# A change to a kernel

A Trainium2 kernel in Tile for eight cores. Each change is traced through the code before it is run; then its result is given, and at the end why.

## The inputs

From the reference program:

~~~python
D_MODEL = 1024
BATCH = 1
SEQ = 512
DEPTH = 1
HEAD_DIM = 64
D_MIX = D_MODEL
SWA_WIDTH = D_MIX // 2
MOBA_WIDTH = D_MIX - SWA_WIDTH
SWA_Q_HEADS = SWA_WIDTH // HEAD_DIM
SWA_KV_HEADS = 2
SWA_KV_WIDTH = SWA_KV_HEADS * HEAD_DIM
MOBA_HEADS = MOBA_WIDTH // HEAD_DIM
N_HEADS_TOTAL = SWA_Q_HEADS + MOBA_HEADS
WINDOW = 128
SWA_BLOCK = 128
MOBA_BLOCK = 256
MOBA_TOPK = 3
MOBA_QCHUNK = 32
NUM_BUCKETS = 32
MAX_DISTANCE = 1024
PLE_DIM = 256
RMS_EPS = 1e-6
IN_SPLITS = (SWA_WIDTH, SWA_KV_WIDTH, SWA_KV_WIDTH, SWA_WIDTH,
             MOBA_WIDTH, MOBA_WIDTH, MOBA_WIDTH, MOBA_WIDTH)
IN_COLS = sum(IN_SPLITS)
kernel_name = "hybrid_swa_sink_moba_t5bias_ple"
_drawn_inputs = setup_float32
def setup_float32(seed: int = 0) -> dict:
    key = jax.random.key(0)
    ks = jax.random.split(key, 12)
    f32 = jnp.float32
    return {
        "x": jax.random.normal(ks[0], (BATCH, SEQ, D_MODEL), f32),
        "p": jax.random.normal(ks[1], (DEPTH, BATCH, SEQ, PLE_DIM), f32),
        "norm_in": 1.0 + 0.02 * jax.random.normal(ks[2], (DEPTH, D_MODEL), f32),
        "w_in": jax.random.normal(ks[3], (DEPTH, D_MODEL, IN_COLS), f32) * D_MODEL ** -0.5,
        "sinks": 0.5 * jax.random.normal(ks[4], (DEPTH, SWA_Q_HEADS), f32),
        "rel_bias": 0.5 * jax.random.normal(ks[5], (NUM_BUCKETS, N_HEADS_TOTAL), f32),
        "w_out": jax.random.normal(ks[6], (DEPTH, D_MIX, D_MODEL), f32) * D_MIX ** -0.5,
        "ple_norm": 1.0 + 0.02 * jax.random.normal(ks[7], (DEPTH, D_MODEL), f32),
        "w_ple_gate": jax.random.normal(ks[8], (DEPTH, D_MODEL, D_MODEL), f32) * D_MODEL ** -0.5,
        "w_ple_proj": jax.random.normal(ks[9], (DEPTH, PLE_DIM, D_MODEL), f32) * (0.5 * PLE_DIM ** -0.5),
        "final_norm": 1.0 + 0.02 * jax.random.normal(ks[10], (D_MODEL,), f32),
    }
def setup_float32(seed=0):
    import zlib
    import numpy as np
    out = dict(_drawn_inputs(seed))
    spreads = {}
    factors = {'norm_in': 8.0,
     'sinks': 54.619,
     'ple_norm': 64.0,
     'final_norm': 8.539,
     'p': 7.411,
     'w_ple_gate': 8.0,
     'w_ple_proj': 7.444}
    for name, (base, spread) in spreads.items():
        noise = np.random.default_rng([zlib.crc32(name.encode()), seed]).standard_normal(out[name].shape)
        drawn = base * np.exp(spread * noise) if base else spread * noise
        out[name] = __import__('jax').numpy.asarray(drawn.astype(out[name].dtype))
    for name, factor in factors.items():
        out[name] = (out[name] * factor).astype(out[name].dtype)
    return out
def setup_inputs():
    return {k: jnp.asarray(v).astype(jnp.bfloat16) for k, v in setup_float32(0).items()}
~~~

## The kernel

This version passes the check below.

~~~python
import math
from contextlib import ExitStack
import numpy as np
import ml_dtypes
import concourse.bass as bass
import concourse.tile as tile
from concourse import mybir
from concourse.kernels.custom_comms.operand import get_peer_info
from concourse.libnrt import PhysicalAddress, logical_to_physical_core_id
F32 = mybir.dt.float32
BF = mybir.dt.bfloat16
F16 = mybir.dt.float16
F32R = mybir.dt.float32r
ALU = mybir.AluOpType
ACTF = mybir.ActivationFunctionType
AX = mybir.AxisListType
GROUPS = [list(range(8))]
NEG = -1.0e30
EPS = 1e-6
MS = 1.0 / 64.0
def input_shard_spec():
    return {}
def _bucket(d):
    n = max(int(d), 0)
    if n < 16:
        return n
    v = np.float32(np.log(np.float32(n) / np.float32(16))) / np.float32(math.log(1024 / 16)) * np.float32(16)
    return min(16 + int(v), 31)
def _onehots():
    oh = np.zeros((33, 1024), np.float32)
    for y in range(640):
        d = 511 - y
        if d >= 0:
            oh[_bucket(d), y] = 1.0
        else:
            oh[32, y] = NEG
    for y in range(384):
        d = 255 - y
        if 0 <= d < 128:
            oh[_bucket(d), 640 + y] = 1.0
        else:
            oh[32, 640 + y] = NEG
    return oh.astype(ml_dtypes.bfloat16)
def kernel(tc, ins, outs):
    nc = tc.nc
    x = ins["x"][0]
    p = ins["p"][0][0]
    w_in = ins["w_in"][0]
    w_out = ins["w_out"][0]
    w_gate = ins["w_ple_gate"][0]
    w_proj = ins["w_ple_proj"][0]
    out = outs[0][0]
    oh_d = nc.inline_tensor(_onehots(), "bias_onehot")
    rv_d = nc.dram_tensor("rv_scratch", [1024], BF)
    engs = {mybir.EngineType.PE, mybir.EngineType.Activation, mybir.EngineType.DVE,
            mybir.EngineType.Pool, mybir.EngineType.SP}
    with (
        tc.sbuf_pool(name="sb", bufs=1) as sb,
        tc.sbuf_pool(name="att", bufs=1) as att,
        tc.psum_pool(name="ps", bufs=1) as ps,
        tc.manual_schedule(engines=engs),
        ExitStack() as stack,
    ):
        def bank(i, shape, dt, name):
            return ps.tile(shape, dt, name=name, tag="b%d" % i)
        def warm(b_, n_, w=512):
            w_ = bank(b_, [128, 512], F32, "wrm")
            for _ in range(n_):
                nc.tensor.matmul(w_[:, 0:w], zt[:, 0:128], zt[:, 0:w], start=True, stop=True)
        def hold(dma, after):
            tc.add_manual_dep(dma.ins, after.ins.name, mybir.DependencyInfo(mybir.DependencyClass.Sync, mybir.DependencyReason.DATA), reason="keep the DMA engines free for the exchange")
        tab = sb.tile([33, 16], BF, name="tab")
        nc.vector.memset(tab[:], 1.0)
        zt = sb.tile([128, 512], BF, name="zt")
        nc.vector.memset(zt[:], 0.0)
        tl = sb.tile([128, 1], F32, name="tl")
        nc.scalar.activation(tl[:], zt[:, 0:1], ACTF.Exp)
        nc.scalar.dma_start(out=tab[0:32, :], in_=ins["rel_bias"][:, :])
        oh = sb.tile([33, 1024], BF, name="oh")
        nc.scalar.dma_start(out=oh[:], in_=oh_d[:, :])
        cst = sb.tile([128, 256], BF, name="cst")
        nc.gpsimd.memset(cst[:], 1.0)
        nc.gpsimd.affine_select(out=cst[:, 0:128], in_=cst[:, 0:128], compare_op=ALU.is_equal, fill=0.0, base=0, pattern=[[-1, 128]], channel_multiplier=1)
        gg = sb.tile([16, 128], BF, name="gg")
        nc.gpsimd.dma_start(out=gg[0:8, :], in_=ins["norm_in"][0].rearrange("(k p) -> k p", p=128))
        nc.gpsimd.dma_start(out=gg[8:16, :], in_=ins["ple_norm"][0].rearrange("(k p) -> k p", p=128))
        xs = sb.tile([128, 4, 1024], BF, name="xs")
        for t in range(4):
            nc.sync.dma_start(out=xs[:, t, :], in_=x[t * 128:(t + 1) * 128, :])
        pid = nc.sync.partition_id()
        warm(7, 6)
        ident = cst[:, 0:128]
        anti = cst[:, 128:256]
        pidg = nc.gpsimd.partition_id()
        tc2 = sb.tile([33, 2], BF, name="tc2")
        nc.gpsimd.tensor_copy(out=tc2[:].rearrange("p (s o) -> p s o", o=1),
                              in_=tab[:].rearrange("p (s h) -> p s h", s=2)[:, :, bass.ds(pidg, 1)])
        id32 = sb.tile([128, 128], F32, name="id32")
        nc.gpsimd.tensor_copy(out=id32[:], in_=ident)
        id16 = sb.tile([128, 128], F16, name="id16")
        nc.gpsimd.tensor_copy(out=id16[:], in_=ident)
        nc.gpsimd.affine_select(out=anti, in_=anti, compare_op=ALU.is_equal, fill=0.0, base=-127, pattern=[[1, 128]], channel_multiplier=1)
        mhalf = sb.tile([128, 4], F32, name="mhalf")
        nc.gpsimd.memset(mhalf[:], -0.5)
        sel = sb.tile([4, 4, 128], F32R, name="sel")
        nc.gpsimd.tensor_copy(out=sel[:], in_=ident[0:4, 0:4].unsqueeze(2).broadcast_to([4, 4, 128]))
        idm = sb.tile([128, 32], BF, name="idm")
        nc.gpsimd.tensor_scalar(out=idm[:], in0=cst[:, bass.ds((pidg % 4) * 32, 32)], scalar1=MS, scalar2=None, op0=ALU.mult)
        sink = sb.tile([128, 8], BF, name="sink")
        nc.gpsimd.dma_start(out=sink[:], in_=ins["sinks"][0:1, :].broadcast_to([128, 8]))
        mA = [sb.tile([128, 8, 32], F16, name="mA%d" % c) for c in range(2)]
        ev = [sb.tile([128, 2, 1024], BF, name="ev%d" % c) for c in range(2)]
        cc = stack.enter_context(tc.collective(replica_groups=GROUPS, shared_outs=[t[:] for t in mA + ev], sems=7))
        W = sb.tile([128, 8, 8, 64], BF, name="W")
        SEG = [(0, 1), (1280, 1), (512, 4), (1792, 1), (768, 1), (2816, 1), (640, 4), (2304, 1)]
        def load_w(s):
            o, dv = SEG[s]
            h = pid if dv == 1 else pid // 4
            nc.sync.dma_start(
                out=W[:, :, s, :],
                in_=w_in[:, o:o + 512 // dv].rearrange("(k p) c -> p k c", p=128)[:, :, bass.ds(h * 64, 64)],
            )
        TB = sb.tile([128, 512], BF, name="TB")
        TS = sb.tile([128, 256], BF, name="TS")
        BB = sb.tile([128, 512], BF, name="BB")
        BS = sb.tile([128, 256], BF, name="BS")
        za = [sb.tile([128, 257], F32, name="za%d" % i) for i in range(4)]
        nsk = sb.tile([128, 1], F32, name="nsk")
        rvc = sb.tile([128, 8], F32, name="rvc")
        rv = sb.tile([8, 128], BF, name="rv")
        wo = sb.tile([128, 8, 1024], BF, name="wo")
        wg = sb.tile([128, 8, 1024], BF, name="wg")
        wp = sb.tile([128, 2, 1024], BF, name="wp")
        pm = sb.tile([32, 2, 256], BF, name="pm")
        fn = sb.tile([128, 256], BF, name="fn")
        xm = sb.tile([128, 2, 1024], BF, name="xm")
        gn = sb.tile([128, 256], BF, name="gn")
        xg = sb.tile([128, 8, 512], F16, name="xg")
        ss = sb.tile([128, 5], F32, name="ss")
        sqj = sb.tile([128, 1024], BF, name="sqj")
        sqj2 = sb.tile([128, 1024], BF, name="sqj2")
        rm = sb.tile([128, 4], F32, name="rm")
        r1 = sb.tile([128, 4], F32, name="r1")
        rh = sb.tile([128, 4], F32, name="rh")
        rg = sb.tile([128, 4], F32, name="rg")
        rT = sb.tile([4, 128], F32R, name="rT")
        rbc = sb.tile([128, 512], F32, name="rbc")
        gf = sb.tile([128, 16], F32, name="gf")
        xt = [bank(k, [128, 2, 512], BF, "xt%d" % k) for k in range(4)]
        def xpose(t, ks=range(8)):
            for k in ks:
                nc.tensor.transpose(xt[k // 2][:, k % 2, t * 128:(t + 1) * 128], xs[:, t, k * 128:(k + 1) * 128], ident)
        def sq_act(t, c0, c1, o):
            nc.scalar.activation(sqj[:, c0:c1], xs[:, t, c0:c1], ACTF.Square, accum_out=ss[:, o:o + 1])
        def sq_dve(t, c0, c1, o):
            nc.vector.scalar_tensor_tensor(
                out=sqj2[:, c0:c1], in0=xs[:, t, c0:c1], scalar=1.0, in1=xs[:, t, c0:c1],
                op0=ALU.mult, op1=ALU.mult, accum_out=ss[:, o:o + 1])
        xpose(0)
        sq_dve(0, 0, 1024, 0)
        sq_act(1, 0, 1024, 1)
        rvp = bank(6, [128, 8], F32, "rvp")
        for j in range(8):
            h = 1 if j < 5 else 0
            nc.tensor.matmul(rvp[:, j:j + 1], oh[:, j * 128:(j + 1) * 128], tc2[:, h:h + 1], start=(j == 0), stop=True, skip_group_check=True)
        gps = bank(4, [128, 16], BF, "gps")
        nc.tensor.transpose(gps[:], gg[:], ident[0:16, 0:16])
        nc.vector.tensor_copy(out=rvc[:], in_=rvp[:])
        nc.vector.tensor_copy(out=gf[:], in_=gps[:])
        xpose(1, range(0, 4))
        rvt = bank(5, [8, 128], F32, "rvt")
        nc.tensor.transpose(rvt[:], rvc[:], id32[:])
        nc.vector.tensor_copy(out=rv[:], in_=rvt[:])
        xpose(1, range(4, 8))
        xpose(2)
        sq_act(2, 0, 1024, 2)
        xpose(3)
        sq_dve(3, 0, 512, 3)
        sq_act(3, 512, 1024, 4)
        warm(7, 3)
        KO = [0, 2, 1, 3, 4, 6, 5, 7]
        for n_, k in enumerate(KO):
            src = xt[k // 2][:, k % 2, :]
            if k in (0, 1, 6):
                nc.scalar.activation(xg[:, k, :], src, ACTF.Copy, scale=gf[:, k:k + 1])
            else:
                nc.vector.tensor_scalar(out=xg[:, k, :], in0=src, scalar1=gf[:, k:k + 1], scalar2=None, op0=ALU.mult)
            if n_ == 1:
                nc.vector.tensor_tensor(out=ss[:, 3:4], in0=ss[:, 3:4], in1=ss[:, 4:5], op=ALU.add)
                nc.vector.tensor_scalar(out=rm[:], in0=ss[:, 0:4], scalar1=1.0 / 1024, scalar2=EPS, op0=ALU.mult, op1=ALU.add)
                nc.gpsimd.tensor_tensor(out=r1[:], in0=rm[:], in1=mhalf[:], op=ALU.pow)
                nc.gpsimd.tensor_scalar(out=nsk[:], in0=sink[:, bass.ds(pidg, 1)], scalar1=-1.0, scalar2=None, op0=ALU.mult)
                for i in range(4):
                    nc.gpsimd.tensor_copy(out=za[i][:, 256:257], in_=nsk[:])
        for s in range(4):
            load_w(s)
        nc.sync.dma_start(out=rv_d[:].rearrange("(a b) -> a b", a=8), in_=rv[:])
        load_w(4)
        rva = rv_d[:]
        load_w(5)
        nc.sync.dma_start(out=TB[:], in_=bass.AP(rva.tensor, 0, [[1, 128], [1, 512]]))
        nc.sync.dma_start(out=TS[:], in_=bass.AP(rva.tensor, 640, [[1, 128], [1, 256]]))
        for s in range(6, 8):
            load_w(s)
        big = []
        for k in range(0, 8, 2):
            for h in range(2):
                big.append(nc.sync.dma_start(
                    out=wo[h * 64:(h + 1) * 64, k:k + 2],
                    in_=w_out[h * 512 + k * 64:h * 512 + (k + 2) * 64, :].rearrange("(s p) n -> p s n", p=64),
                ))
        for dst, src, kn in ((wg, w_gate, 8), (wp, w_proj, 2)):
            for k in range(kn):
                for h in range(2):
                    big.append(nc.sync.dma_start(out=dst[:, k, h * 512:(h + 1) * 512], in_=src[k * 128:(k + 1) * 128, h * 512:(h + 1) * 512]))
        for n in range(4, len(big)):
            hold(big[n], big[n - (4 if n < 8 else 6)])
        qT = sb.tile([128, 512], F16, name="qT")
        kT = sb.tile([128, 512], F16, name="kT")
        qps = bank(7, [128, 512], F32, "qps")
        kps = [bank(5, [128, 256], F32, "kps0"), bank(6, [128, 256], F32, "kps1")]
        rbp = bank(0, [128, 512], F32, "rbp")
        for k in KO:
            nc.tensor.matmul(qps[:], W[:, k, 0:2, :].rearrange("p a b -> p (a b)"), xg[:, k, :], start=(k == KO[0]), stop=(k == KO[-1]))
            if k == KO[-3]:
                rtp = bank(4, [4, 128], F32, "rtp")
                nc.tensor.transpose(rtp[:], r1[:], id32[:])
        nc.vector.tensor_copy(out=rT[:], in_=rtp[:])
        def k_proj(c, ks):
            for k in ks:
                nc.tensor.matmul(kps[c][:], W[:, k, 2:4, :].rearrange("p a b -> p (a b)"), xg[:, k, c * 256:(c + 1) * 256], start=(k == KO[0]), stop=(k == KO[-1]))
        k_proj(0, KO[:2])
        for t in range(4):
            nc.tensor.matmul(rbp[:, t * 128:(t + 1) * 128], sel[:, t, :], rT[:], start=True, stop=True)
        k_proj(0, KO[2:])
        bsp = bank(4, [128, 256], F32, "bsp")
        nc.tensor.matmul(bsp[:], anti, TS[:], start=True, stop=True)
        bbp = bank(1, [128, 512], F32, "bbp")
        nc.tensor.matmul(bbp[:], anti, TB[:], start=True, stop=True)
        for c in range(2):
            nc.scalar.copy(rbc[:, c * 256:(c + 1) * 256], rbp[:, c * 256:(c + 1) * 256])
        nc.scalar.activation(BS[:], bsp[:], ACTF.Copy, scale=-1.0)
        nc.scalar.activation(BB[:], bbp[:], ACTF.Copy, scale=-1.0)
        nc.vector.tensor_scalar(out=rh[:], in0=r1[:], scalar1=0.5 * MS, scalar2=None, op0=ALU.mult)
        nc.vector.tensor_scalar(out=rg[:], in0=r1[:], scalar1=0.5, scalar2=None, op0=ALU.mult)
        f1 = sb.tile([128, 32], F32, name="f1")
        fold = sb.tile([128, 4, 32], F32, name="fold")
        nc.vector.tensor_reduce(f1[:], ident.rearrange("p (b m) -> p m b", m=32), axis=AX.X, op=ALU.add)
        nc.gpsimd.dma_start(out=pm[:], in_=p.rearrange("(c n) f -> n c f", c=2)[bass.ds(pidg * 32, 32)])
        for t_, v_ in ((gn, ins["ple_norm"][0]), (fn, ins["final_norm"])):
            for q in range(4):
                nc.gpsimd.dma_start(out=t_[q * 32:(q + 1) * 32, :], in_=v_[q * 256:(q + 1) * 256].unsqueeze(0).broadcast_to([32, 256]))
        for c in range(2):
            nc.gpsimd.tensor_copy(out=xm[:, c:c + 1, :], in_=xs[:, bass.ds(pidg // 4 + 2 * c, 1), :])
        nc.gpsimd.tensor_copy(out=fold[:], in_=f1[:].unsqueeze(1).broadcast_to([128, 4, 32]))
        def evac_q(c):
            cs = slice(c * 256, (c + 1) * 256)
            nc.vector.scalar_tensor_tensor(out=qT[:, cs], in0=qps[:, cs], scalar=-0.125, in1=rbc[:, cs], op0=ALU.mult, op1=ALU.mult)
        def evac_k(c):
            cs = slice(c * 256, (c + 1) * 256)
            nc.vector.tensor_tensor(out=kT[:, cs], in0=kps[c][:], in1=rbc[:, cs], op=ALU.mult)
        v = sb.tile([128, 4, 128], F16, name="v")
        th = sb.tile([128, 4, 128], F32, name="th")
        sg = sb.tile([128, 4, 128], F32, name="sg")
        vgp = {}
        def proj(c, s, tl_=(0, 1)):
            if 0 in tl_:
                vgp[c, s] = bank(3 if (c, s) == (1, 4) else s // 2 - 2, [128, 2, 128], F32, "vg%d%d" % (c, s))
            for t in tl_:
                for k in range(8):
                    nc.tensor.matmul(
                        vgp[c, s][:, t, :], xg[:, k, (2 * c + t) * 128:(2 * c + t + 1) * 128],
                        W[:, k, s:s + 2, :].rearrange("p a b -> p (a b)"),
                        start=(k == 0 and t == 0), stop=(k == 7), skip_group_check=True,
                    )
        def half(c):
            return slice(2 * c, 2 * c + 2)
        def v_evac(c):
            nc.vector.tensor_tensor(out=v[:, half(c)], in0=vgp[c, 6][:], in1=rh[:, half(c)].unsqueeze(2).broadcast_to([128, 2, 128]), op=ALU.mult)
        def g_tanh(c):
            for t in range(2):
                nc.scalar.activation(th[:, 2 * c + t], vgp[c, 4][:, t, :], ACTF.Tanh, scale=rg[:, 2 * c + t:2 * c + t + 1])
        def g_silu(c):
            nc.vector.scalar_tensor_tensor(out=sg[:, half(c)], in0=th[:, half(c)], scalar=1.0, in1=vgp[c, 4][:], op0=ALU.add, op1=ALU.mult)
        mixT = [sb.tile([128, 256], F16, name="mixT%d" % c) for c in range(2)]
        st = {}
        def lo_(i):
            return 0 if i else 128
        def scores(i):
            n = 128 * (i + 1)
            lo = lo_(i)
            Sa = bank(2 + 2 * (i % 2), [128, 256], F32, "Sa%d" % i)
            Sb = bank(3 + 2 * (i % 2), [128, 512], F32, "Sb%d" % i)
            nc.tensor.matmul(Sa[:, lo:256], qT[0:64, i * 128:(i + 1) * 128], kT[0:64, 128 * (i - 1) + lo:128 * (i + 1)], start=True, stop=True)
            nc.tensor.matmul(Sb[:, 0:n], qT[64:128, i * 128:(i + 1) * 128], kT[64:128, 0:n], start=True, stop=True)
            st[i] = dict(Sa=Sa, Sb=Sb)
            st[i]["nm"] = att.tile([128, 2], F32, name="nm%d" % i)
            st[i]["sums"] = att.tile([128, 2], F32, name="sums%d" % i)
        def max_a(i):
            lo = lo_(i)
            nc.vector.tensor_tensor_reduce(out=za[i][:, lo:256], in0=st[i]["Sa"][:, lo:256], in1=BS[:, lo:256],
                                           scale=1.0, scalar=nsk[:], op0=ALU.add, op1=ALU.min, accum_out=st[i]["nm"][:, 0:1])
        def max_b(i):
            n = 128 * (i + 1)
            st[i]["zb"] = att.tile([128, 512], F32, name="zb%d" % i)
            nc.vector.tensor_tensor_reduce(out=st[i]["zb"][:, 0:n], in0=st[i]["Sb"][:, 0:n], in1=BB[:, 512 - n:512],
                                           scale=1.0, scalar=3.0e38, op0=ALU.add, op1=ALU.min, accum_out=st[i]["nm"][:, 1:2])
        def exp_a(i):
            d, lo = st[i], lo_(i)
            d["Pa"] = att.tile([128, 257], F16, name="Pa%d" % i)
            nc.scalar.activation(d["Pa"][:, lo:257], za[i][:, lo:257], ACTF.Exp, bias=d["nm"][:, 0:1], scale=-1.0, accum_out=d["sums"][:, 0:1])
        def exp_b(i):
            d, n = st[i], 128 * (i + 1)
            d["Pb"] = att.tile([128, 512], F16, name="Pb%d" % i)
            nc.scalar.activation(d["Pb"][:, 0:n], d["zb"][:, 0:n], ACTF.Exp, bias=d["nm"][:, 1:2], scale=-1.0, accum_out=d["sums"][:, 1:2])
        def ptrans(i):
            d = st[i]
            j0 = 0 if i else 1
            PT = bank((6, 7, 2, 4)[i], [128, 6, 128], F16, "PT%d" % i)
            d["PT"] = PT
            if i == 3:
                d["PT2"] = bank(5, [128, 3, 128], F16, "PTx")
            for j in range(j0, 2):
                nc.tensor.transpose(PT[:, j, :], d["Pa"][:, j * 128:(j + 1) * 128], id16[:])
            for j in range(i + 1):
                o = d["PT2"][:, j - 1, :] if i == 3 and j > 0 else PT[:, 2 + j, :]
                nc.tensor.transpose(o, d["Pb"][:, j * 128:(j + 1) * 128], id16[:])
        def pt_copy(i, act=False):
            d = st[i]
            j0, PT = (0 if i else 1), d["PT"]
            d["PTs"] = att.tile([128, 6, 128], F16, name="PTs%d" % i)
            if i == 3:
                nc.scalar.copy(d["PTs"][:, 0:3, :], PT[:, 0:3, :])
                nc.vector.tensor_copy(out=d["PTs"][:, 3:6, :], in_=d["PT2"][:])
            elif act:
                nc.scalar.copy(d["PTs"][:, j0:3 + i, :], PT[:, j0:3 + i, :])
            else:
                nc.vector.tensor_copy(out=d["PTs"][:, j0:3 + i, :], in_=PT[:, j0:3 + i, :])
        def recip(i):
            d = st[i]
            d["rs"] = att.tile([128, 2], F32, name="rs%d" % i)
            nc.vector.reciprocal(out=d["rs"][:], in_=d["sums"][:])
        def scale_r(i):
            st[i]["rq"] = att.tile([128, 2], F32, name="rq%d" % i)
            nc.gpsimd.tensor_tensor(out=st[i]["rq"][:], in0=st[i]["rs"][:], in1=r1[:, i:i + 1].broadcast_to([128, 2]), op=ALU.mult)
        def scale_gate(i, eng=nc.gpsimd):
            c = i // 2
            if i % 2 == 0:
                st["sgr", c] = att.tile([128, 4, 64], F32, name="sgr%d" % c)
            h = 2 * (i % 2)
            eng.tensor_tensor(
                out=st["sgr", c][:, h:h + 2, :], in0=sg[:, i, :].rearrange("p (s d) -> p s d", s=2),
                in1=st[i]["rq"][:].unsqueeze(2).broadcast_to([128, 2, 64]), op=ALU.mult)
        def pv(i):
            d, c = st[i], i // 2
            PTs = d["PTs"]
            j0 = 0 if i else 1
            if i % 2 == 0:
                st["O", c] = bank(6 + c, [128, 4, 64], F32, "O%d" % c)
            O = st["O", c]
            h = 2 * (i % 2)
            for j in range(j0, 2):
                nc.tensor.matmul(O[:, h, :], PTs[:, j, :], v[:, i - 1 + j, 0:64], start=(j == j0), stop=(j == 1), skip_group_check=True)
            for j in range(i + 1):
                nc.tensor.matmul(O[:, h + 1, :], PTs[:, 2 + j, :], v[:, j, 64:128], start=(j == 0), stop=(j == i), skip_group_check=True)
        def mix_(c):
            st["mix", c] = att.tile([128, 256], F16, name="mix%d" % c)
            nc.vector.tensor_tensor(out=st["mix", c][:].rearrange("p (s d) -> p s d", s=4), in0=st["O", c][:], in1=st["sgr", c][:], op=ALU.mult)
        def mtrans(c):
            mT = bank(6, [128, 256], F16, "mT%d" % c)
            for i in range(2):
                nc.tensor.transpose(mT[:, i * 128:(i + 1) * 128], st["mix", c][:, i * 128:(i + 1) * 128], id16[:])
            if c == 0:
                nc.scalar.copy(mixT[c][:], mT[:])
            else:
                nc.vector.tensor_copy(out=mixT[c][:], in_=mT[:])
        yb = [sb.tile([128, 256], BF, name="yb%d" % c) for c in range(2)]
        pmT = sb.tile([128, 2, 2, 32], BF, name="pmT")
        s2 = {}
        def ple_t():
            pT2 = bank(2, [128, 2, 2, 32], BF, "pT2")
            for c in range(2):
                for k in range(2):
                    nc.tensor.transpose(pT2[:, c, k, :], pm[:, c, k * 128:(k + 1) * 128], ident[0:32, 0:32])
            nc.vector.tensor_copy(out=pmT[:], in_=pT2[:])
        def ple_mm(c):
            s2["pp", c] = bank(2 + c, [128, 256], F32, "pp%d" % c)
            for k in range(2):
                for q in range(4):
                    nc.tensor.matmul(s2["pp", c][q * 32:(q + 1) * 32, :], pmT[:, c, k, :], wp[:, k, q * 256:(q + 1) * 256],
                                     start=(k == 0), stop=(k == 1))
        def out_x(c):
            px = bank(4 + c, [128, 256], F32, "px%d" % c)
            for q in range(4):
                nc.tensor.matmul(px[q * 32:(q + 1) * 32, :], idm[:], xm[:, c, q * 256:(q + 1) * 256], start=True, stop=False)
            s2[c] = dict(px=px)
        def out_mm(c):
            px = s2[c]["px"]
            for s in range(8):
                for q in range(4):
                    nc.tensor.matmul(px[q * 32:(q + 1) * 32, :], mA[c][:, s, :], wo[:, s, q * 256:(q + 1) * 256], start=False, stop=(s == 7))
        def out_ev(c):
            px = s2[c]["px"]
            x1h = att.tile([128, 256], F16, name="x1h%d" % c)
            nc.vector.tensor_tensor(out=x1h[:], in0=px[:], in1=gn[:], op=ALU.mult)
            sq2 = att.tile([128, 2], F32, name="sq2%d" % c)
            junk = att.tile([128, 256], BF, name="junk%d" % c)
            nc.scalar.activation(junk[:], px[:], ACTF.Square, accum_out=sq2[:, 0:1])
            s2[c].update(sq2=sq2, junk=junk, x1h=x1h)
        def norm_t(c):
            d = s2[c]
            x1p = bank(3, [128, 2, 128], F16, "x1p%d" % c)
            for j in range(2):
                nc.tensor.transpose(x1p[:, j, :], d["x1h"][:, j * 128:(j + 1) * 128], id16[:])
            d["x1T"] = att.tile([128, 2, 4, 32], F16, name="x1T%d" % c)
            nc.vector.tensor_copy(out=d["x1T"][:], in_=x1p[:].rearrange("p j (q r) -> p j q r", q=4))
        def norm_r(c):
            d = s2[c]
            fp = bank(c, [128, 1], F32, "fpa%d" % c)
            nc.tensor.matmul(fp[:], fold[:].rearrange("p a b -> p (a b)"), d["sq2"][:, 0:1], start=True, stop=True)
            rm2 = att.tile([128, 1], F32, name="rm2%d" % c)
            nc.vector.tensor_scalar(out=rm2[:], in0=fp[:], scalar1=4.0 / 1024, scalar2=EPS / 1024, op0=ALU.mult, op1=ALU.add)
            d["r2"] = att.tile([128, 1], F32, name="r2%d" % c)
            nc.gpsimd.tensor_tensor(out=d["r2"][:], in0=rm2[:], in1=mhalf[:, 0:1], op=ALU.pow)
        def gate(c, ks):
            d = s2[c]
            if ks[0] == 0:
                d["pg"] = bank(6 + c, [128, 256], F32, "pg%d" % c)
            for k in ks:
                for q in range(4):
                    nc.tensor.matmul(d["pg"][q * 32:(q + 1) * 32, :], d["x1T"][:, k % 2, k // 2, :], wg[:, k, q * 256:(q + 1) * 256], start=(k == 0), stop=(k == 7))
        def gate_tanh(c):
            d = s2[c]
            d["tg"] = att.tile([128, 256], F32, name="tg%d" % c)
            nc.scalar.activation(d["tg"][:], d["pg"][:], ACTF.Tanh, scale=d["r2"][:])
        def fin_u(c):
            d = s2[c]
            d["u"] = att.tile([128, 256], F32, name="u%d" % c)
            nc.vector.scalar_tensor_tensor(out=d["u"][:], in0=d["tg"][:], scalar=1.0, in1=s2["pp", c][:], op0=ALU.add, op1=ALU.mult)
        def fin_y(c):
            d = s2[c]
            d["y"] = att.tile([128, 256], F32, name="y%d" % c)
            nc.vector.scalar_tensor_tensor(out=d["y"][:], in0=d["u"][:], scalar=0.5 * MS, in1=d["px"][:], op0=ALU.mult, op1=ALU.add)
            nc.scalar.activation(d["junk"][:], d["y"][:], ACTF.Square, accum_out=d["sq2"][:, 1:2])
        def fin_f(c, eng):
            d = s2[c]
            d["yf"] = att.tile([128, 256], F32, name="yf%d" % c)
            eng.tensor_tensor(out=d["yf"][:], in0=d["y"][:], in1=fn[:], op=ALU.mult)
        def fin_r(c):
            d = s2[c]
            fq = bank(c, [128, 1], F32, "fpb%d" % c)
            nc.tensor.matmul(fq[:], fold[:].rearrange("p a b -> p (a b)"), d["sq2"][:, 1:2], start=True, stop=True)
            rm3 = att.tile([128, 1], F32, name="rm3%d" % c)
            nc.vector.tensor_scalar(out=rm3[:], in0=fq[:], scalar1=4.0 / 4096, scalar2=EPS / 4096, op0=ALU.mult, op1=ALU.add)
            d["r3"] = att.tile([128, 1], F32, name="r3%d" % c)
            nc.gpsimd.tensor_tensor(out=d["r3"][:], in0=rm3[:], in1=mhalf[:, 0:1], op=ALU.pow)
        def fin_o(c):
            d = s2[c]
            nc.vector.tensor_scalar(out=yb[c][:], in0=d["yf"][:], scalar1=d["r3"][:], scalar2=None, op0=ALU.mult)
        def place(arm, r):
            lg = arm.logical - arm.logical % 8 + r
            return PhysicalAddress.from_phys(logical_to_physical_core_id(lg, arm.node_id_4), node_id=arm.node_id_4)
        def link(arm, r):
            return get_peer_info(place(arm, r), place(arm, 0))
        def to_root(arm, cc, c):
            r = arm.logical % 8
            to = link(arm, r)
            sem = cc.sems[2 + 2 * c + r // 4].sem
            row = r % 4 * 32
            cc.remote_dma_fused([bass.RemoteDMATransfer(dma_engine_mask=to.peer_dma_mask, pieces=[
                ([bass.Src(yb[c][q * 32:(q + 1) * 32, :])],
                 [bass.Dst(ev[c][row:row + 32, r // 4, q * 256:(q + 1) * 256], rid=to.peer_routing_id, pnc=to.peer_pid, write_sem=sem)])
                for q in range(4)])], local_sem=cc.sems[6])
        def engines(arm, r):
            return bin(link(arm, r).peer_dma_mask).count("1")
        ov = out.rearrange("(c h r) f -> c h r f", c=2, h=2)
        evac_q(0)
        evac_k(0)
        scores(0)
        scores(1)
        k_proj(1, KO)
        for i in range(2):
            max_a(i)
            exp_a(i)
            max_b(i)
            exp_b(i)
        evac_q(1)
        evac_k(1)
        proj(0, 4)
        g_tanh(0)
        proj(0, 6)
        ptrans(0)
        pt_copy(0)
        scores(2)
        max_a(2)
        exp_a(2)
        ptrans(1)
        v_evac(0)
        max_b(2)
        exp_b(2)
        scores(3)
        max_a(3)
        exp_a(3)
        max_b(3)
        exp_b(3)
        pt_copy(1)
        proj(1, 6)
        recip(0)
        recip(1)
        scale_r(0)
        scale_r(1)
        g_silu(0)
        scale_gate(0)
        scale_gate(1)
        proj(1, 4)
        g_tanh(1)
        ptrans(2)
        recip(2)
        scale_r(2)
        v_evac(1)
        pv(0)
        pv(1)
        pt_copy(2, act=True)
        recip(3)
        scale_r(3)
        ptrans(3)
        g_silu(1)
        scale_gate(2)
        pt_copy(3)
        mix_(0)
        scale_gate(3, nc.vector)
        pv(2)
        pv(3)
        mtrans(0)
        cc.remote_dma_broadcast_einops(mA[0][:], mixT[0][:], remote_sem=cc.sems[0], rearrange="R p (S t) -> S p R t")
        mix_(1)
        ple_t()
        mtrans(1)
        cc.remote_dma_broadcast_einops(mA[1][:], mixT[1][:], remote_sem=cc.sems[1], rearrange="R p (S t) -> S p R t")
        out_x(0)
        out_x(1)
        cc.wait_inc(cc.sems[0], 16, acquire=[mA[0][:]])
        out_mm(0)
        out_ev(0)
        cc.wait_inc(cc.sems[1], 16, acquire=[mA[1][:]])
        out_mm(1)
        norm_t(0)
        out_ev(1)
        norm_r(0)
        gate(0, range(3))
        norm_t(1)
        gate(0, range(3, 8))
        gate_tanh(0)
        norm_r(1)
        ple_mm(0)
        gate(1, range(8))
        gate_tanh(1)
        ple_mm(1)
        fin_u(0)
        fin_y(0)
        fin_u(1)
        fin_y(1)
        fin_f(0, nc.gpsimd)
        fin_r(0)
        fin_f(1, nc.vector)
        fin_o(0)
        for arm in tc.SwitchCoreId([mybir.EngineType.Pool], n=256):
            to_root(arm, cc, 0)
        fin_r(1)
        fin_o(1)
        for arm in tc.SwitchCoreId([mybir.EngineType.Pool, mybir.EngineType.SP, mybir.EngineType.Activation], n=256):
            to_root(arm, cc, 1)
            if arm.logical % 8 == 0:
                for c in range(2):
                    for h in range(2):
                        cc.wait_inc(cc.sems[2 + 2 * c + h], sum(engines(arm, h * 4 + r) for r in range(4)), acquire=[ev[c][:, h, :]])
                        (nc.sync, nc.scalar)[h].dma_start(out=ov[c][h], in_=ev[c][:, h, :])
            cc.wait_inc(cc.sems[6], 2 * engines(arm, arm.logical % 8), acquire_for_writing=[yb[0][:], yb[1][:]], block_collective=True)
~~~

## The check

Each version is built for the chip and then run in the instruction-level simulator with its race detector on. The run must end, and the outputs must be finite and agree with the reference within bounds. A version can fail by a data race, a semaphore race, a deadlock, NaN or inf, wrong values, a read of memory that it has not written, or a refusal by the build. The simulator fills memory that was never written with NaN and refuses most reads of bytes that still belong to an earlier tile. Tile gives a tile its slot at its first write; tiles of one tag take their slots in the order in which the code first writes them, while other ready work may be reordered; a deadlock over slots is found when the kernel is built. The race detector takes semaphore waits and drains, with what follows from them, as order. Queue order serves between TensorE's matmuls and transposes, except in the row-tile case below; on another engine it does not order a compute instruction's write after an earlier compute instruction's read, whatever the distance. It also counts as data races, when nothing orders them, two engines on one PSUM bank and 32-partition quadrant, reads included; two matmuls from different row tiles of one tiling mode into one bank and quadrant; and two Pool instructions in which different Q7 cores both read or both write the same 16 partitions, the cores being counted from each operand's start partition. A wait on an engine's compute instruction covers its earlier compute instructions. Most reads of SBUF or PSUM bytes last written under another tensor's name are refused, padding included.

## Change 1, to the kernel above

~~~diff
--- before.py
+++ after.py
@@ -132,9 +132,12 @@
         wg = sb.tile([128, 8, 1024], BF, name="wg")
         wp = sb.tile([128, 2, 1024], BF, name="wp")
         pm = sb.tile([32, 2, 256], BF, name="pm")
-        fn = sb.tile([128, 256], BF, name="fn")
+        gfr = sb.tile([4, 2, 256], BF, name="gfr")
+        sel4 = sb.tile([4, 4, 32], BF, name="sel4")
+        gfn = sb.tile([128, 2, 256], BF, name="gfn")
+        gn = gfn[:, 0, :]
+        fn = gfn[:, 1, :]
         xm = sb.tile([128, 2, 1024], BF, name="xm")
-        gn = sb.tile([128, 256], BF, name="gn")
         xg = sb.tile([128, 8, 512], F16, name="xg")
         ss = sb.tile([128, 5], F32, name="ss")
         sqj = sb.tile([128, 1024], BF, name="sqj")
@@ -197,11 +200,11 @@
         nc.sync.dma_start(out=rv_d[:].rearrange("(a b) -> a b", a=8), in_=rv[:])
         load_w(4)
         rva = rv_d[:]
-        load_w(5)
+        for s in range(5, 7):
+            load_w(s)
+        nc.sync.dma_start(out=TS[:], in_=bass.AP(rva.tensor, 640, [[1, 128], [1, 256]]))
         nc.sync.dma_start(out=TB[:], in_=bass.AP(rva.tensor, 0, [[1, 128], [1, 512]]))
-        nc.sync.dma_start(out=TS[:], in_=bass.AP(rva.tensor, 640, [[1, 128], [1, 256]]))
-        for s in range(6, 8):
-            load_w(s)
+        load_w(7)
         big = []
         for k in range(0, 8, 2):
             for h in range(2):
@@ -247,9 +250,9 @@
         fold = sb.tile([128, 4, 32], F32, name="fold")
         nc.vector.tensor_reduce(f1[:], ident.rearrange("p (b m) -> p m b", m=32), axis=AX.X, op=ALU.add)
         nc.gpsimd.dma_start(out=pm[:], in_=p.rearrange("(c n) f -> n c f", c=2)[bass.ds(pidg * 32, 32)])
-        for t_, v_ in ((gn, ins["ple_norm"][0]), (fn, ins["final_norm"])):
-            for q in range(4):
-                nc.gpsimd.dma_start(out=t_[q * 32:(q + 1) * 32, :], in_=v_[q * 256:(q + 1) * 256].unsqueeze(0).broadcast_to([32, 256]))
+        nc.gpsimd.tensor_copy(out=sel4[:], in_=ident[0:4, 0:4].unsqueeze(2).broadcast_to([4, 4, 32]))
+        for t_, v_ in ((0, ins["ple_norm"][0]), (1, ins["final_norm"])):
+            nc.gpsimd.dma_start(out=gfr[:, t_, :], in_=v_.rearrange("(q f) -> q f", q=4))
         for c in range(2):
             nc.gpsimd.tensor_copy(out=xm[:, c:c + 1, :], in_=xs[:, bass.ds(pidg // 4 + 2 * c, 1), :])
         nc.gpsimd.tensor_copy(out=fold[:], in_=f1[:].unsqueeze(1).broadcast_to([128, 4, 32]))
@@ -265,7 +268,7 @@
         vgp = {}
         def proj(c, s, tl_=(0, 1)):
             if 0 in tl_:
-                vgp[c, s] = bank(3 if (c, s) == (1, 4) else s // 2 - 2, [128, 2, 128], F32, "vg%d%d" % (c, s))
+                vgp[c, s] = bank({(0, 4): 0, (0, 6): 1, (1, 6): 7, (1, 4): 3}[c, s], [128, 2, 128], F32, "vg%d%d" % (c, s))
             for t in tl_:
                 for k in range(8):
                     nc.tensor.matmul(
@@ -316,8 +319,9 @@
         def ptrans(i):
             d = st[i]
             j0 = 0 if i else 1
-            PT = bank((6, 7, 2, 4)[i], [128, 6, 128], F16, "PT%d" % i)
-            d["PT"] = PT
+            if i == 0:
+                st["PT01"] = bank(6, [128, 8, 128], F16, "PT01")
+            PT = d["PT"] = st["PT01"][:, 4:8, :] if i == 1 else st["PT01"] if i == 0 else bank(2 * i - 2, [128, 6, 128], F16, "PT%d" % i)
             if i == 3:
                 d["PT2"] = bank(5, [128, 3, 128], F16, "PTx")
             for j in range(j0, 2):
@@ -325,6 +329,11 @@
             for j in range(i + 1):
                 o = d["PT2"][:, j - 1, :] if i == 3 and j > 0 else PT[:, 2 + j, :]
                 nc.tensor.transpose(o, d["Pb"][:, j * 128:(j + 1) * 128], id16[:])
+        def pt_copy01():
+            d = att.tile([128, 8, 128], F16, name="PTs01")
+            nc.vector.tensor_copy(out=d[:, 1:8, :], in_=st["PT01"][:, 1:8, :])
+            st[0]["PTs"] = d
+            st[1]["PTs"] = d[:, 4:8, :]
         def pt_copy(i, act=False):
             d = st[i]
             j0, PT = (0 if i else 1), d["PT"]
@@ -356,7 +365,7 @@
             PTs = d["PTs"]
             j0 = 0 if i else 1
             if i % 2 == 0:
-                st["O", c] = bank(6 + c, [128, 4, 64], F32, "O%d" % c)
+                st["O", c] = bank((6, 1)[c], [128, 4, 64], F32, "O%d" % c)
             O = st["O", c]
             h = 2 * (i % 2)
             for j in range(j0, 2):
@@ -367,7 +376,7 @@
             st["mix", c] = att.tile([128, 256], F16, name="mix%d" % c)
             nc.vector.tensor_tensor(out=st["mix", c][:].rearrange("p (s d) -> p s d", s=4), in0=st["O", c][:], in1=st["sgr", c][:], op=ALU.mult)
         def mtrans(c):
-            mT = bank(6, [128, 256], F16, "mT%d" % c)
+            mT = bank((0, 2)[c], [128, 256], F16, "mT%d" % c)
             for i in range(2):
                 nc.tensor.transpose(mT[:, i * 128:(i + 1) * 128], st["mix", c][:, i * 128:(i + 1) * 128], id16[:])
             if c == 0:
@@ -378,7 +387,7 @@
         pmT = sb.tile([128, 2, 2, 32], BF, name="pmT")
         s2 = {}
         def ple_t():
-            pT2 = bank(2, [128, 2, 2, 32], BF, "pT2")
+            pT2 = bank(7, [128, 2, 2, 32], BF, "pT2")
             for c in range(2):
                 for k in range(2):
                     nc.tensor.transpose(pT2[:, c, k, :], pm[:, c, k * 128:(k + 1) * 128], ident[0:32, 0:32])
@@ -402,7 +411,7 @@
         def out_ev(c):
             px = s2[c]["px"]
             x1h = att.tile([128, 256], F16, name="x1h%d" % c)
-            nc.vector.tensor_tensor(out=x1h[:], in0=px[:], in1=gn[:], op=ALU.mult)
+            nc.vector.tensor_tensor(out=x1h[:], in0=px[:], in1=gn, op=ALU.mult)
             sq2 = att.tile([128, 2], F32, name="sq2%d" % c)
             junk = att.tile([128, 256], BF, name="junk%d" % c)
             nc.scalar.activation(junk[:], px[:], ACTF.Square, accum_out=sq2[:, 0:1])
@@ -445,7 +454,7 @@
         def fin_f(c, eng):
             d = s2[c]
             d["yf"] = att.tile([128, 256], F32, name="yf%d" % c)
-            eng.tensor_tensor(out=d["yf"][:], in0=d["y"][:], in1=fn[:], op=ALU.mult)
+            eng.tensor_tensor(out=d["yf"][:], in0=d["y"][:], in1=fn, op=ALU.mult)
         def fin_r(c):
             d = s2[c]
             fq = bank(c, [128, 1], F32, "fpb%d" % c)
@@ -487,56 +496,58 @@
         evac_q(1)
         evac_k(1)
         proj(0, 4)
-        g_tanh(0)
-        proj(0, 6)
-        ptrans(0)
-        pt_copy(0)
         scores(2)
         max_a(2)
+        g_tanh(0)
         exp_a(2)
-        ptrans(1)
-        v_evac(0)
         max_b(2)
         exp_b(2)
         scores(3)
         max_a(3)
         exp_a(3)
-        max_b(3)
-        exp_b(3)
-        pt_copy(1)
-        proj(1, 6)
         recip(0)
         recip(1)
         scale_r(0)
         scale_r(1)
+        max_b(3)
+        exp_b(3)
+        ptrans(0)
+        ptrans(1)
+        proj(0, 6)
+        proj(1, 6)
+        pt_copy01()
+        v_evac(0)
         g_silu(0)
         scale_gate(0)
         scale_gate(1)
         proj(1, 4)
         g_tanh(1)
+        v_evac(1)
         ptrans(2)
         recip(2)
         scale_r(2)
-        v_evac(1)
         pv(0)
         pv(1)
         pt_copy(2, act=True)
         recip(3)
         scale_r(3)
         ptrans(3)
+        mix_(0)
         g_silu(1)
         scale_gate(2)
         pt_copy(3)
-        mix_(0)
         scale_gate(3, nc.vector)
+        mtrans(0)
+        cc.remote_dma_broadcast_einops(mA[0][:], mixT[0][:], remote_sem=cc.sems[0], rearrange="R p (S t) -> S p R t")
+        gfp = bank(3, [128, 2, 256], F32, "gfp")
+        nc.tensor.matmul(gfp[:], sel4[:].rearrange("p a b -> p (a b)"), gfr[:], start=True, stop=True)
         pv(2)
         pv(3)
-        mtrans(0)
-        cc.remote_dma_broadcast_einops(mA[0][:], mixT[0][:], remote_sem=cc.sems[0], rearrange="R p (S t) -> S p R t")
+        ple_t()
         mix_(1)
-        ple_t()
         mtrans(1)
         cc.remote_dma_broadcast_einops(mA[1][:], mixT[1][:], remote_sem=cc.sems[1], rearrange="R p (S t) -> S p R t")
+        nc.scalar.copy(gfn[:], gfp[:])
         out_x(0)
         out_x(1)
         cc.wait_inc(cc.sems[0], 16, acquire=[mA[0][:]])
~~~

### Trace

1. The hunks in order.
- Constants: `fn` and `gn` as tiles go; `gfr` [4,2,256], `sel4` [4,4,32] and `gfn` [128,2,256] come, with `gn` and `fn` as views of `gfn`.
- Loads: `load_w(6)` moves ahead of TS and TB, TS goes before TB, and `load_w(7)` comes last.
- Pool: eight broadcast DMAs become one `tensor_copy` into `sel4` and two DMAs into `gfr`.
- `proj`: (0,4) uses bank 0, (0,6) bank 1, (1,6) bank 7, (1,4) bank 3.
- `ptrans`: blocks 0 and 1 share `PT01` [128,8,128] F16 in bank 6; blocks 2 and 3 stay in banks 2 and 4.
- `pt_copy01` is new: one copy of slots 1 to 7.
- `O` banks become 6 and 1; `mT` banks 0 and 2; `pT2` bank 7.
- `out_ev` and `fin_f` read the views.
- The main sequence is reordered; a matmul `gfp` in bank 3 and a scalar copy into `gfn` are added.

2. Constants. `sel4[p,a,b] = ident[p,a]` for p in 0..3, so the flattened stationary operand is [4,128], and column a*32+b selects row a. `gfr[q,t,f]` is element q*256+f of vector t. The product at partition q*32+b is therefore `gfr[q,t,:]`, the same layout that the eight broadcast DMAs produced. The output is 2*256*4 = 2048 bytes, exactly one bank, with 512 columns. Multiplying bf16 by 1.0 and adding zeros is exact, and the copy back to bf16 loses nothing. All four rows of `gfr` are written by the two DMAs, and `sel4` is written whole by Pool. Values and initialisation close here.

3. Who writes `gfn` before it is read? `nc.scalar.copy(gfn[:], gfp[:])` comes ahead of `out_x(0)`, and the first reader is `out_ev(0)` through `gn`. Both halves are written, so `fin_f` through `fn` is also covered. Pool reads `fn` from SBUF, never from PSUM, so that operand is legal.

4. Loads. TS and TB still follow the DMA that writes `rv_d`; their offsets, 640 and 0, are unchanged. TS and TB are separate tiles, so their exchange alters no data. The `big` list and its holds are untouched.

5. Does `proj` leave a bank before its user is done? Bank 0 held `rbp`, read by the two scalar copies into `rbc`, then takes vg04. Bank 1 held `bbp`, read into BB, then takes vg06. Bank 7 held `qps`, whose last reader is `evac_q(1)`, before `proj(1, 6)`. Bank 3 held Sb2, whose reader `max_b(2)` precedes `proj(1, 4)`. The readers are issued ahead of the new writers, and Tile makes the slot dependencies.

6. `ptrans`, by hand. A slot of `PT01` is 128*2 = 256 bytes, so eight slots fill 2048 bytes, one bank.
- i = 0: j0 = 1, so the Pa loop runs j = 1 only and writes slot 1 (bytes 256..511). The Pb loop runs j = 0 only and writes `PT[:, 2 + 0, :]`, slot 2 (bytes 512..767).
- i = 1: PT is `PT01[:, 4:8, :]`. Pa j = 0,1 writes view slots 0 and 1, bank slots 4 and 5. Pb j = 0,1 writes view slots 2 and 3, bank slots 6 and 7.

The written set is {1, 2, 4, 5, 6, 7}. Slots 0 and 3 get no write.

7. `pt_copy01` reads `st["PT01"][:, 1:8, :]`, that is slots 1, 2, 3, 4, 5, 6, 7. Is slot 3 (bytes 768..1023) written by something else under the name PT01? The only writes into the tile are the two `ptrans` calls; no memset of it is printed. Each transpose writes one 128-element slot of even length, so none spills into slot 3. The removed code copied `j0:3 + i`, which for block 0 was 1:3, and so stayed inside written slots.

8. What do those bytes hold? Earlier users of tag b6 are `rvp` ([128,8] F32, bytes 0..31) and `kps1` ([128,256] F32, bytes 0..1023). `k_proj(1, KO)` writes all 1024 bytes of `kps1`, covering 768..1023. So slot 3 still holds the last quarter of `kps1`, from another tensor that shares the bank. The check says that most reads of bytes last written under another tensor's name are refused, padding included. That the copied slot 3 is never used by `pv` does not help: `pv(0)` uses PTs slots 1 and 2 and `pv(1)` uses 4..7, so the value is harmless, but the read itself is the fault.

9. Does that read happen on every schedule? `pt_copy01()` is called once, unconditionally, after both transposes, on the vector engine and on every core. No later instruction can supply slot 3 beforehand, since the next tile of bank 6 is `O0`, which waits for this copy.

10. The rest of the banks. `O0` takes bank 6 after `pt_copy01`. `O1` takes bank 1 after `v_evac(0)`. `mT0` takes bank 0 after `g_silu(0)` has read vg04. `mT1` takes bank 2 after `pt_copy(2)`. `pT2` takes bank 7 after `v_evac(1)`. `gfp` takes bank 3 after `g_silu(1)`, and `x1p0` follows its scalar copy. Each needed reader is earlier in the listing.

11. Can the reorder close a cycle of waits? In listing order `ptrans(0)` and `ptrans(1)` come after exp 0 and 1, `pt_copy01` after both, `pv(0)` after that and after `v_evac(0)`, and `mix_(0)` after `pv(1)` and `scale_gate(1)`. `gfp` needs `g_silu(1)`, which needs `g_tanh(1)`, both earlier. `recip(0)` needs sums written by the exps of block 0. Every producer stands above its consumer, so no cycle shows.

12. Collectives. The two broadcasts and their semaphores keep the same order, arguments and counts; only the place of the first relative to `pv(2)` changes. `mtrans(0)` fills `mixT[0]` before it is sent.

13. Weighing. The copy of slots 1 to 7 reads slot 3 of `PT01`, whose bytes were last written by `kps1`; this is certain, and it comes well before the exchange. Numerically the output would be unaffected, so wrong values are not the expected form. The forecast is a refused read of bytes that still belong to another tile.

Verdict before the run: it reads memory that it has not written, or goes out of bounds (chance of passing: 4 in 100).

### Result

The version read memory that it had not written, or went out of bounds.

~~~text
concourse.bass_interp.WorkerFailure: Worker process crashed during simulation: 1 (exit code 1), 2 (exit code 1), 3 (exit code 1), 4 (exit code 1), 5 (exit code 1), 6 (exit code 1), 7 (exit code 1), 8 (exit code 1)
Worker 1 raised RuntimeError: Attempt to read data for psum tensor PT01_453 (id: 26) accessed memory that's potentially conflicting with
- kps1_309 (line 65, id: 12)
(The other workers' errors are in this exception's `raised`, and on stderr.)
~~~

## Trying a fix

Steps 6 to 9 found this: the message's PT01_453 is read in slot 3 by `pt_copy01`, where kps1_309 wrote last. Closing the gap is enough: with block 1 in slots 3 to 6, one copy of 1:7 reads written slots only.

~~~diff
--- before.py
+++ after.py
@@ -322,5 +322,5 @@
             if i == 0:
                 st["PT01"] = bank(6, [128, 8, 128], F16, "PT01")
-            PT = d["PT"] = st["PT01"][:, 4:8, :] if i == 1 else st["PT01"] if i == 0 else bank(2 * i - 2, [128, 6, 128], F16, "PT%d" % i)
+            PT = d["PT"] = st["PT01"][:, 3:7, :] if i == 1 else st["PT01"] if i == 0 else bank(2 * i - 2, [128, 6, 128], F16, "PT%d" % i)
             if i == 3:
                 d["PT2"] = bank(5, [128, 3, 128], F16, "PTx")
@@ -332,7 +332,7 @@
         def pt_copy01():
             d = att.tile([128, 8, 128], F16, name="PTs01")
-            nc.vector.tensor_copy(out=d[:, 1:8, :], in_=st["PT01"][:, 1:8, :])
+            nc.vector.tensor_copy(out=d[:, 1:7, :], in_=st["PT01"][:, 1:7, :])
             st[0]["PTs"] = d
-            st[1]["PTs"] = d[:, 4:8, :]
+            st[1]["PTs"] = d[:, 3:7, :]
         def pt_copy(i, act=False):
             d = st[i]
~~~

Block 0 fills slots 1 and 2 and block 1 fills 3 to 6, so the copy of 1:7 touches no foreign byte, and `pv(1)` finds its four slots through the shifted view. Slots 0 and 7 are neither written nor read. Tile sizes stay as they were. The remaining risk is a second fault behind the first, in the new bank order or `gfn`; the bank hand-overs recount cleanly. Chance of passing: 90 in 100.

The patched version passed the check.

The patched version passed, so the run confirms that slot 3 was the fault and that nothing it hid fails this check; it was not run on a chip. The patch cures the fault: the gap is closed, the single copy of both blocks stays, and no order is added. The copy is one slot shorter and nothing of the change is given up. The printed code shows no other place to mend. The three edited lines were tested only together.

## Why change 1 failed

The deciding rule, that most reads of bytes last written under another tensor's name are refused, is stated in the check. Before the change `PT0` and `PT1` were separate tiles, each copied as `PT[:, j0:3 + i, :]`, which took in written slots only.

Only the checker objects: by the code the stale slot reaches no result, since `pv` never reads its copy. Neither version was run on a chip.

The trace in hindsight. Steps 6 to 8 decided it: the written set against the copied range, and the bytes that `kps1` covers. Recounted, these hold.

Step 12 is false in "only the place of the first relative to `pv(2)` changes": the first broadcast also moves ahead of `pv(3)`, and the `gfp` matmul now follows it. The order, arguments and counts of the broadcasts are as stated there.

The failing run stopped at the copy and settles nothing later. The patched version, which differs only in the slots of block 1 and the copied range, supports the closings on banks, loads, `gfn` and the collectives in the simulator. No step rested on left-out lines.

To carry over. When two PSUM tiles are packed into one so that a single copy evacuates both, list the slots that each writer fills and compare them with the copied range; the bytes of a gap slot belong to the earlier tile that last wrote them, or were never written, and the check refuses their read even when no one uses its copy.
